# A change to a kernel

A Trainium2 kernel in raw Bass for eight cores. Each change is traced through the code before it is run; then its result is given, and at the end why.

## The inputs

From the reference program:

~~~python
D_MODEL = 1024
BATCH = 16
SEQ = 256
DEPTH = 1
DEC_BATCH = 2
DEC_SEQ = 1024
GRID_W = 64
D_CONV = D_MODEL
CONV_W = 3
DN_HEADS = 8
DN_HEAD_DIM = 128
D_DN = DN_HEADS * DN_HEAD_DIM
DN_CONV_W = 3
CHUNK = 64
D_FF = 2816
N_ADA = 9
N_IN = 3 * D_CONV + 4 * D_DN + 2 * D_MODEL + 4 * DN_HEADS
EPS = 1e-6
POS_BASE = 10000.0
def setup_inputs(seed: int = 0) -> dict:
    key = jax.random.key(seed)
    ks = jax.random.split(key, 32)
    f32 = jnp.float32
    L = DEPTH
    def nrm(k, shape, scale):
        return jax.random.normal(k, shape, f32) * scale
    dt = jnp.exp(jax.random.uniform(ks[18], (L, 2, DN_HEADS), f32, np.log(1e-3), np.log(1e-1)))
    return {
        'x_prompt': nrm(ks[0], (BATCH, SEQ, D_MODEL), 1.0),
        'x_sample': nrm(ks[1], (DEC_BATCH, DEC_SEQ, D_MODEL), 1.0),
        'state_dn_fwd': nrm(ks[2], (DEC_BATCH, L, DN_HEADS, DN_HEAD_DIM, DN_HEAD_DIM), 0.05),
        'state_dn_bwd': nrm(ks[3], (DEC_BATCH, L, DN_HEADS, DN_HEAD_DIM, DN_HEAD_DIM), 0.05),
        'c': nrm(ks[4], (DEC_BATCH, D_MODEL), 1.0),
        'c_ctx': nrm(ks[5], (D_MODEL,), 1.0),
        'ada_w': nrm(ks[6], (L, D_MODEL, N_ADA * D_MODEL), 0.5 * D_MODEL ** -0.5),
        'ada_b': nrm(ks[7], (L, N_ADA * D_MODEL), 0.02),
        'norm_ffn1': 1.0 + nrm(ks[8], (L, D_MODEL), 0.02),
        'ffn1_w_gate': nrm(ks[9], (L, D_MODEL, D_FF), D_MODEL ** -0.5),
        'ffn1_w_up': nrm(ks[10], (L, D_MODEL, D_FF), D_MODEL ** -0.5),
        'ffn1_w_down': nrm(ks[11], (L, D_FF, D_MODEL), D_FF ** -0.5),
        'norm_mix': 1.0 + nrm(ks[12], (L, D_MODEL), 0.02),
        'w_in': nrm(ks[13], (L, D_MODEL, N_IN), D_MODEL ** -0.5),
        'conv_w': nrm(ks[14], (L, CONV_W, D_CONV), CONV_W ** -0.5),
        'conv_out_w': nrm(ks[15], (L, D_CONV, D_MODEL), D_CONV ** -0.5),
        'dn_conv_w': nrm(ks[16], (L, DN_CONV_W, 3 * D_DN), DN_CONV_W ** -0.5),
        'dn_a_log': jnp.log(jax.random.uniform(ks[17], (L, 2, DN_HEADS), f32, 1.0, 16.0)),
        'dn_dt_bias': dt + jnp.log(-jnp.expm1(-dt)),
        'dn_norm_w': 1.0 + nrm(ks[19], (L, DN_HEAD_DIM), 0.02),
        'dn_out_w': nrm(ks[20], (L, D_DN, D_MODEL), D_DN ** -0.5),
        'w_o': nrm(ks[21], (L, D_MODEL, D_MODEL), D_MODEL ** -0.5),
        'norm_ffn2': 1.0 + nrm(ks[22], (L, D_MODEL), 0.02),
        'ffn2_w_gate': nrm(ks[23], (L, D_MODEL, D_FF), D_MODEL ** -0.5),
        'ffn2_w_up': nrm(ks[24], (L, D_MODEL, D_FF), D_MODEL ** -0.5),
        'ffn2_w_down': nrm(ks[25], (L, D_FF, D_MODEL), D_FF ** -0.5),
        'norm_f': 1.0 + nrm(ks[26], (D_MODEL,), 0.02),
    }
~~~

## The kernel

This version passes the check below. Parts that the changes do not touch are left out, as marked.

~~~python
import math
import numpy as np
from contextlib import ExitStack
import concourse.bass as bass
import concourse.mybir as mybir
from concourse.bass_utils import run_bass_kernel_spmd
F32 = mybir.dt.float32
BF16 = mybir.dt.bfloat16
AF = mybir.ActivationFunctionType
ALU = mybir.AluOpType
T = 1024
D = 1024
# ... lines 13 to 15 left out
H = 8
# ... lines 17 to 19 left out
MERGE = (1, 2, 4, 8, 16, 32, 64)
# ... lines 21 to 26 left out
    def up(self, key, by=1):
        self.n += by
        self.table[key] = self.n
        return self.sem, by
    def at(self, key):
        return self.sem, (self.table[key] if self.final else self.table.get(key, 1))
# ... lines 33 to 35 left out
    def wait_ge(self, sem, value):
        if self.past.get(sem.name, 0) < value:
            self.past[sem.name] = value
            self.e.wait_ge(sem, value)
def build_nc(final):
# ... lines 41 to 63 left out
    sf_out = dout("sf", [4, H, 128, 128])
    sb_out = dout("sb", [4, H, 128, 128])
    x_s = nc.dram_tensor("x_s", [D, T], F32, kind="Internal").ap()
    with ExitStack() as es:
        def sb(name, shape, dt):
            return es.enter_context(nc.sbuf_tensor("t_" + name, list(shape), dt))
        def sig(name):
            return Sig(nc, es, name, final)
# ... lines 72 to 74 left out
        ring = [sb(f"ring{i}", [128, 4096], BF16) for i in range(RING)]
        cf = sb("cf", [128, 384], F32)
        cb = sb("cb", [128, 2592], BF16)
        cl = sb("cl", [128, 48], F32)
        PT = sb("PT", [128, 256], F32)
        mod = sb("mod", [128, 72], F32)
        modx = sb("modx", [128, 64], F32)
        scb = sb("scb", [128, NT], BF16)
        sc32 = sb("sc32", [128, NT], F32)
        rstd = sb("rstd", [128, T], F32)
        scr = [sb(f"scr{i}", [128, T], F32) for i in range(2)]
        scrb = [sb(f"scrb{i}", [128, T], BF16) for i in range(2)]
        mx = sb("mx", [128, 64], F32)
# ... lines 88 to 93 stand in the diff
        epsq = sb("epsq", [128, 1], F32)
        tri = [cf[:, 0:128], cf[:, 128:256]]
        ones32 = cf[:, 256:384]
        identb = cb[:, 0:128]
        onesb = cb[:, 128:256]
        neg_y = [cb[:, 256:384], cb[:, 384:512]]
        neg_a = [cb[:, 512:640], cb[:, 640:768]]
        merge = [[cb[:, 768 + (d * 7 + i) * 128:896 + (d * 7 + i) * 128] for i in range(7)] for d in range(2)]
        pst = [es.enter_context(nc.psum_tensor(f"ps{i}", [128, 1024], F32)) for i in range(4)]
        def bank(i):
            return pst[i // 2][:, (i % 2) * 512:(i % 2) * 512 + 512]
# ... lines 105 to 116 left out
        def carve(n, dt=BF16, home="arena"):
            a = (arena if home == "arena" else xbf)[:, place[home]:place[home] + n]
            place[home] += n
            return a.bitcast(F32) if dt == F32 else a
# ... lines 121 to 127 left out
        Yh, Rm, RT, Mh, BEK = [], [], [], [], []
        for d in range(2):
            for lst in (Yh, Rm, RT, Mh, BEK):
                lst.append(tiles8(carve(1024)))
        mi = arena[:, prep:prep + 8192].rearrange("p (j t) -> p j t", j=8)
        rows32 = arena[:, prep:prep + 5120].bitcast(F32)
        fs = arena[:, prep + 5120:prep + 6656].rearrange("p (t n) -> p t n", t=8)
        fsv = fs.rearrange("p t (q s i) -> p t q s i", q=4, s=3)
        Dx = [carve(1024, F32) for _ in range(2)]
        ktok = tiles8(carve(1024))
        zs = carve(1024)
# ... lines 139 to 145 stand in the diff
        uv = carve(2048, home="x").rearrange("p (t n) -> p t n", t=16)
        wT = [tiles8(carve(1024, home="x")) for d in range(2)]
        oacc = rstd
        assert place["arena"] <= arena.shape[1] and place["x"] <= 16384, place
# ... lines 150 to 164 left out
        def over(m_, n):
            return m_.unsqueeze(1).to_broadcast([128, n, 128])
        def t8(ps):
            return ps[:, 0:1024].rearrange("p (t n) -> p t n", t=8)
        def blocks(a, b, k):
            return a.rearrange("p t (n two b) -> p t n two b", two=2, b=b)[:, :, :, k, :]
        def blocks1(a, t, b, k):
            return a[:, t, :].rearrange("p (n two b) -> p n two b", two=2, b=b)[:, :, k, :]
# ... lines 173 to 175 left out
        def flat(a):
            return a.rearrange("p t n -> p (t n)")
# ... lines 178 to 191 left out
        sqb = [flat(ktok), scrb[0][:], scrb[1][:], zs]
        def tail_pair(n):
            return pst[(2 + n) % 3]
        def t4(ps):
            return ps.rearrange("p (t n) -> p t n", t=4)
        ld_c = [sig(f"const_in{i}") for i in range(6)]
        ld_dn = [sig(f"down_in{i}") for i in range(8)]
# ... lines 199 to 205 stand in the diff
        const = sig("constants_set")
        x_pos = sig("x_with_pos")
        ada_mm, mod_done, modx_done = sig("ada_mm"), sig("mod"), sig("modx")
        nsq, nmm, rln, rs = sig("norm_square"), sig("norm_mm"), sig("norm_ln"), sig("rstd")
        na, u_done, u_odd = sig("norm_scaled"), sig("u"), sig("u_odd")
        g_mm, u_mm, sg, hm = sig("gate_mm"), sig("up_mm"), sig("silu_gate"), sig("h")
        dn_mm, xup = sig("down_mm"), sig("x_updated")
        row_mm, row_act, row_dve = sig("rows_mm"), sig("rows_act"), sig("rows_dve")
        st_x = sig("x_spilled")
        pa_mm, pa_act, pa_dve = sig("qkv_mm"), sig("qkv_act"), sig("qkv_dve")
        sq_mm, vt_mm, vt_act = sig("square_sum_mm"), sig("v_turn_mm"), sig("v_turned")
        f_mm, f_act, f_dve = sig("fill_mm"), sig("fill_act"), sig("fill_dve")
# ... lines 218 to 220 left out
        kk_mm, dx_mm, dx_act, ya_dve = sig("kk_mm"), sig("exponent_mm"), sig("exponent_act"), sig("y_and_a")
        tk_dve = sig("k_scaled")
        m_mm, m_dve, r_mm, r_act, rt_mm, rt_act = sig("merge_mm"), sig("merge_dve"), sig("r_mm"), sig("r_act"), sig("rt_mm"), sig("rt_act")
        aside = sig("merge_identity")
        us_mm, u_dve, u_act, w_mm, w_act, w_dve = (
            sig("u_solved_mm"), sig("u_fwd_solved"), sig("u_bwd_solved"), sig("w_solved_mm"), sig("w_fwd_solved"), sig("w_bwd_solved"))
        sc_v, sc_o, sc_s, vn_done, o_act, o_dve, s_new, s_out = (
            sig("scan_v_mm"), sig("scan_o_mm"), sig("scan_s_mm"), sig("v_new"), sig("o_by_act"), sig("o_by_dve"), sig("state"), sig("state_f32"))
        ho_mm, ho_act, ho_dve = sig("out_norm_mm"), sig("out_norm_act"), sig("og")
        yb_mm, mi_b = sig("y_b_mm"), sig("mix_b")
        cv_act, cv_dve = sig("conv_act"), sig("conv_dve")
# ... lines 232 to 284 left out
        def _(e):
# ... lines 286 to 456 left out
            def fill(h, name):
                key = (h, name)
                q.wait_ge(*fill_freed(key))
                b = fill_bank(key)
                if name[0] == "H":
                    f, cols = stack("a", int(name[1]) // 2)[0], half_of("H" + str(int(name[1]) % 2))[0]
                    q.wait_ge(*ld_st.at(h))
                    m_ = e.matmul(b, lhsT=onesb[f, :], rhs=stackR[f, cols], start=True, stop=True)
                elif name == "T":
                    for t in range(8):
                        m_ = e.transpose(b.bitcast(BF16)[:, t * 128:(t + 1) * 128], kq[h][:, t, 0, :], identb)
                elif name == "D":
                    q.wait_ge(*loaded(("ada", 10 + h)))
                    r = slot(("ada", 10 + h))
                    for t_ in range(4):
                        for c in range(8):
                            m_ = e.matmul(b[:, t_:t_ + 1], lhsT=r[:, c * 512 + t_ * 128:c * 512 + (t_ + 1) * 128], rhs=scb[:, c:c + 1], start=(c == 0), stop=(c == 7))
                else:
                    chunk, part = {"C": (("cxab", h), 0), "X": (("cxab", h), 1), "A": (("cxab", h), 2), "B": (("cxab", h), 3),
                                   "Z": (("zg", h - 1), 0), "G": (("zg", h - 1), 1)}[name[0]]
                    q.wait_ge(*loaded(chunk))
                    r = slot(chunk)
                    cols = half_of(name)[0]
                    for c in range(8):
                        m_ = e.matmul(b, lhsT=r[:, part * 1024 + c * 128:part * 1024 + (c + 1) * 128], rhs=uT[:, c, cols], start=(c == 0), stop=(c == 7))
                m_.then_inc(*f_mm.up(key))
            def kk(h, g):
                if g == 0:
                    q.wait_ge(*(w_act.at(h - 1) if h > 0 else pa_dve.at((22, "r"))))
                else:
                    q.wait_ge(*ya_dve.at((h, 1, 0, "a")))
# ... lines 488 to 491 left out
            def exponent(h, g, a):
                for d in range(2):
                    if a == "y":
                        if g == 0:
                            q.wait_ge(*(w_dve.at(h - 1) if h > 0 else pa_dve.at((23, "r"))))
                        else:
                            q.wait_ge(*dx_act.at((h, d, 0, "a")))
                    else:
                        q.wait_ge(*dx_act.at((h, d, g, "y")))
                    e.matmul(bank(2 + d).rearrange("p (q n) -> p q n", q=4), lhsT=identb, rhs=over((neg_y if a == "y" else neg_a)[d], 4), start=True, stop=False)
                q.wait_ge(*ld_st.at(h))
                for p in range(4):
                    t = 4 * g + p
                    for d in range(2):
                        rows = stack(a, d)[2]
# ... lines 507 to 535 stand in the diff
                for d in range(2):
                    q.wait_ge(*m_dve.at((h, d, lv)))
                    q.wait_ge(*aside.at((h, d, lv)))
                    if lv == 6:
                        q.wait_ge(*rt_act.at((h, d, 5)))
                    for t in range(8):
                        i = e.matmul(bank(2 * d + lv % 2)[:, t * 64:(t + 1) * 64], lhsT=Mh[d][:, t, :], rhs=blocks1(RT[d], t, b, 1 - d), start=True, stop=True)
                    i.then_inc(*rt_mm.up((h, d, lv)))
            def solve(h):
                for d in range(2):
                    q.wait_ge(*rt_act.at((h, d, 6)))
# ... lines 547 to 551 left out
                for d in range(2):
                    q.wait_ge(*(u_act if d else u_dve).at(h))
                    q.wait_ge(*tk_dve.at((h, d, "bek")))
                    for t in range(8):
                        i = e.matmul(pst[d][:, t * 128:(t + 1) * 128], lhsT=BEK[d][:, t, :], rhs=RT[d][:, t, :], start=True, stop=True)
                    i.then_inc(*w_mm.up((h, d)))
            def state(h, d, n):
                return s0h[h % 2][:, d, :] if n == 0 else Sbf[(n - 1) % 2][:, d, :]
            def scan_v(h, n):
                if n == 0:
                    q.wait_ge(*w_act.at(h))
                    q.wait_ge(*w_dve.at(h))
                    q.wait_ge(*tk_dve.at((h, 1, "kd")))
# ... lines 565 to 571 stand in the diff
                else:
                    q.wait_ge(*s_new.at((h, 1, n - 1) if n % 2 else (h, n - 1)))
                for d in range(2):
                    i = e.matmul(bank(7)[:, d * 128:(d + 1) * 128], lhsT=wT[d][:, (n, 7 - n)[d], :], rhs=state(h, d, n), start=True, stop=True)
                i.then_inc(*sc_v.up((h, n)))
            def scan_os(h, n):
# ... lines 578 to 581 left out
                i.then_inc(*sc_s.up((h, n)))
# ... lines 583 to 592 left out
            def out_norm(h):
                q.wait_ge(*ho_act.at((h, "sq")))
# ... lines 595 to 598 left out
            for h in range(H):
# ... lines 600 to 603 left out
                for g in range(2):
# ... lines 605 to 608 left out
                    fill(h, ("X0", "X1")[g])
                    if h == 0:
                        v_turn(6 + g)
                    exponent(h, g, "a")
                    if h > 0:
                        scan_os(h - 1, g)
                    if g == 0:
                        fill(h, "C1")
# ... lines 617 to 623 stand in the diff
                    fill(h, "Z0")
                for lv in range(1, 7):
                    merge_m(h, lv)
                    if h > 0:
                        scan_v(h - 1, lv + 1)
                    name = ("Z1", "G0", "G1", "A0", "A1", "B0")[lv - 1]
                    if h > 0 or name[0] not in "ZG":
                        fill(h, name)
# ... lines 632 to 639 left out
            def dn_out(n, heads):
                j = n - 10
                ps, r, c0 = tail_pair(n), slot(("dn_out", j // 4)), (j % 4) * 128
                q.wait_ge(*loaded(("dn_out", j // 4)))
                q.wait_ge(*(ya.at(n - 5) if n < 13 else mi_b.at(n - 13)))
                for half in range(2):
                    for c in heads:
                        q.wait_ge(*ho_dve.at((c, "og")))
# ... lines 648 to 651 left out
            def tail(n):
# ... lines 653 to 658 left out
                ps = tail_pair(n)
                j = (n - 2) % 8
                c0 = (j % 4) * 128
                if n < 2:
                    q.wait_ge(*loaded(("zg", 7)))
                    r = slot(("zg", 7))
                    dense(ps, lambda c: r[:, n * 1024 + c * 128:n * 1024 + (c + 1) * 128], ucol, 8).then_inc(*tl_mm.up(n))
                else:
                    q.wait_ge(*loaded(("conv_out", j // 4)))
                    r = slot(("conv_out", j // 4))
                    dense(ps, lambda c: r[:, c * 512 + c0:c * 512 + c0 + 128], lambda c: zc[:, c, :], 8).then_inc(*ya_mm.up(j))
# ... lines 670 to 697 left out
        def _(e):
# ... lines 699 to 705 left out
            def rstd_of(k, half):
# ... lines 707 to 709 left out
                e.activation(out=rstd[:, c], in_=bank(6 + half), func=AF.Ln, scale=1.0 / D, bias=epsc[:, 0:1]).then_inc(*rln.up((k, half)))
                q.wait_ge(*rln.at((k, half)))
                e.activation(out=rstd[:, c], in_=rstd[:, c], func=AF.Exp, scale=-0.5).then_inc(*rs.up((k, half)))
# ... lines 713 to 775 left out
            def qkv_silu(i):
                q.wait_ge(*pa_dve.at((i, "conv")))
                if i < 16:
                    dst = kq[i % 8][:, :, i // 8, :]
                    e.activation(out=dst, in_=tiles8(scr[i % 2][:]), func=AF.Silu).then_inc(*pa_act.up((i, "silu")))
# ... lines 781 to 784 left out
                else:
                    q.wait_ge(*(sq_mm.at(i - 4) if i < 20 else vt_mm.at(i - 20)))
                    e.activation(out=sqb[i % 4], in_=scr[i % 2][:], func=AF.Silu).then_inc(*pa_act.up((i, "silu")))
            def v_out(h):
                q.wait_ge(*vt_mm.at(h))
                e.activation(out=flat(vtok[h]), in_=bank(7).bitcast(BF16), func=AF.Identity).then_inc(*vt_act.up(h))
            def row_out(a):
                q.wait_ge(*row_mm.at(("fr", a)))
                e.activation(out=fr[a], in_=bank(6).bitcast(BF16)[0:96, :], func=AF.Identity).then_inc(*row_act.up(f"fr{a}"))
            for i in range(25):
# ... lines 795 to 800 left out
                if i == 4:
                    q.wait_ge(*row_dve.at("dt"))
                    e.activation(out=colsT[:, 2, :].rearrange("p (t i) -> p t i", t=8), in_=RP[:, :, 0:16], func=AF.Sigmoid).then_inc(*row_act.up("beta"))
                    e.activation(out=W0, in_=W0, func=AF.Exp).then_inc(*row_act.up("e"))
                    e.activation(out=AL, in_=cl[:, 32:48], func=AF.Exp).then_inc(*row_act.up("al"))
                    q.wait_ge(*row_act.at("e"))
                    e.activation(out=W0, in_=W0, func=AF.Ln, bias=onec[:, 0:1]).then_inc(*row_act.up("sp"))
                elif i == 10:
                    q.wait_ge(*row_dve.at("tg"))
                    e.activation(out=glc[:], in_=bank(7)[:, 384:512].rearrange("p (t i) -> p t i", t=8), func=AF.Exp).then_inc(*row_act.up("glc"))
                    e.activation(out=LB, in_=BM, func=AF.Ln).then_inc(*row_act.up("lb"))
                elif i == 19:
                    q.wait_ge(*sq_mm.at(15))
                    for d in range(2):
                        e.activation(out=LK[:, :, d * 8:d * 8 + 8], in_=bank(6)[:, 0:64].rearrange("p (t i) -> p t i", t=8), func=AF.Ln, bias=epsc[:, 0:1])
                        e.activation(out=LQ[:, :, d * 8:d * 8 + 8], in_=bank(6)[:, 64:128].rearrange("p (t i) -> p t i", t=8), func=AF.Ln, scale=128.0, bias=epsq[:, 0:1]).then_inc(*row_act.up(("lq", d)))
                elif i == 21:
                    q.wait_ge(*row_dve.at("py"))
                    e.activation(out=colsT[:, 0, :].rearrange("p (t i) -> p t i", t=8), in_=Q4[:, :, 2, :], func=AF.Exp).then_inc(*row_act.up("fy"))
                    e.activation(out=colsT[:, 1, :].rearrange("p (t i) -> p t i", t=8), in_=KE, func=AF.Exp).then_inc(*row_act.up("ke"))
# ... lines 821 to 823 left out
            def fill(h, name):
                key = (h, name)
                b = fill_bank(key)
                q.wait_ge(*f_mm.at(key))
                if name == "T":
                    if h == 0:
                        q.wait_ge(*vt_mm.at(4))
                    if h > 0:
                        q.wait_ge(*tk_dve.at((h - 1, 1, "bek")))
                        q.wait_ge(*tk_dve.at((h - 1, 1, "kd")))
                    e.activation(out=flat(ktok), in_=b.bitcast(BF16), func=AF.Identity).then_inc(*f_act.up(key))
                    return
                cols, tt = half_of(name[0] + str(int(name[1]) % 2))
                if name[0] == "H":
                    d = int(name[1]) // 2
                    if h == 0:
                        q.wait_ge(*st_x.at(7))
                    elif h >= 2:
                        q.wait_ge(*sc_o.at((h - 2, 7)))
                    e.activation(out=qd[h % 2][d][:, tt, :], in_=t4(b), func=AF.Exp).then_inc(*f_act.up(key))
                elif name[0] == "Z":
                    if h > 1:
                        q.wait_ge(*ho_dve.at((h - 2, "og")))
                    e.activation(out=zs[:, cols], in_=b, func=AF.Silu).then_inc(*f_act.up(key))
                elif name[0] == "A":
                    q.wait_ge(*kk_mm.at((h, 1)))
                    q.wait_ge(*gc_dve.at((h, 1)))
                    e.activation(out=kq[h][:, tt, 1, :], in_=t4(b), func=AF.Sigmoid).then_inc(*f_act.up(key))
                else:
                    q.wait_ge(*us_mm.at((h - 1, 1)))
                    e.activation(out=vtok[h - 1][:, tt, :], in_=t4(b), func=AF.Sigmoid).then_inc(*f_act.up(key))
            def conv_mid(h):
                q.wait_ge(*f_dve.at((h, "X1")))
# ... lines 857 to 860 left out
                e.activation(out=scr[1][:], in_=scr[0][:], func=AF.Identity, scale=PT[:, 120 + h:121 + h]).then_inc(*cv_act.up((h, "mid")))
            def exponent(h, g, a):
                for d in range(2):
                    q.wait_ge(*dx_mm.at((h, d, g, a)))
                    if a == "a":
                        q.wait_ge(*ya_dve.at((h, d, g, "y")))
                    elif g == 1:
                        q.wait_ge(*ya_dve.at((h, d, 0, "a")))
# ... lines 869 to 874 stand in the diff
                    for d in range(2):
                        q.wait_ge(*r_mm.at((h, d, lv)))
                        e.activation(out=blocks(Rm[d], b, d), in_=bank(2 * d + 1 - lv % 2).rearrange("p (t n b) -> p t n b", t=8, b=b), func=AF.Identity).then_inc(*r_act.up((h, d, lv)))
                for d in range(2):
                    q.wait_ge(*rt_mm.at((h, d, lv)))
                    e.activation(out=blocks(RT[d], b, 1 - d), in_=bank(2 * d + lv % 2).rearrange("p (t n b) -> p t n b", t=8, b=b), func=AF.Identity).then_inc(*rt_act.up((h, d, lv)))
            def u_out(h):
# ... lines 882 to 884 left out
                e.activation(out=uv[:, 8:16, :], in_=t8(pst[1]), func=AF.Identity).then_inc(*u_act.up(h))
            def w_out(h):
                q.wait_ge(*w_mm.at((h, 0)))
                if h > 0:
                    q.wait_ge(*sc_v.at((h - 1, 7)))
                e.activation(out=flat(wT[0]), in_=pst[0][:], func=AF.Identity).then_inc(*w_act.up(h))
            def scan(h, n):
# ... lines 892 to 898 stand in the diff
                e.activation(out=scrb[1][:], in_=oacc[:], func=AF.Square).then_inc(*ho_act.up((h, "sq")))
            def out_rs(h):
                ps = pst[3]
# ... lines 902 to 908 stand in the diff
                    v_out(5)
                for g in range(2):
                    exponent(h, g, "y")
                    if h == 0:
                        v_out(6 + g)
                    exponent(h, g, "a")
                    if h > 0:
# ... lines 916 to 921 stand in the diff
                        fill(h, "H3")
                    if lv == 2:
                        conv_mid(h)
                    name = ("Z0", "Z1", "G0", "G1", "A0", "A1")[lv - 1]
                    if h > 0 or name[0] == "A":
                        fill(h, name)
# ... lines 928 to 936 left out
            for n in range(8):
                scan(7, n)
                if n == 0:
                    q.wait_ge(*tl_mm.at(0))
                    q.wait_ge(*ho_dve.at((6, "og")))
                    e.activation(out=zs, in_=tail_pair(0)[:], func=AF.Silu).then_inc(*tl_act.up(0))
                elif n == 1:
                    q.wait_ge(*tl_mm.at(1))
                    e.activation(out=flat(vtok[7]), in_=tail_pair(1)[:], func=AF.Sigmoid).then_inc(*tl_act.up(1))
# ... lines 946 to 952 left out
        def _(e):
            q = Lane(e)
            def derive_scale(k, normcol):
                e.scalar_tensor_tensor(out=modx[:, k * 8:k * 8 + 8], in0=mod[:, (3 * k + 1) * 8:(3 * k + 2) * 8], scalar=1.0,
                                       in1=PT[:, normcol:normcol + 8], op0=ALU.add, op1=ALU.mult).then_inc(*modx_done.up((k, 0)))
# ... lines 958 to 961 left out
            def ada(g0, g1):
                q.wait_ge(*ada_mm.at(g1 - 1))
                e.tensor_tensor(out=mod[:, g0 * 4:g1 * 4], in0=bank(7)[:, g0 * 4:g1 * 4], in1=PT[:, g0 * 4:g1 * 4], op=ALU.add).then_inc(*mod_done.up(g0))
                q.wait_ge(*mod_done.at(g0))
            def x_update(k, j, half):
                c, m = slice(half * 512, half * 512 + 512), half * 8 + j
                if k == 1:
                    q.wait_ge(*ld_x[j].at(1))
                    q.wait_ge(*wo_mm.at((j, half)))
                    ps = wo_bank(m)
                else:
                    q.wait_ge(*dn_mm.at((k // 2, j, half)))
                    ps = down_bank(k // 2, m)
                e.scalar_tensor_tensor(out=xT[:, j, c], in0=ps, scalar=modx[:, 24 + k * 8 + j:25 + k * 8 + j], in1=xT[:, j, c],
                                       op0=ALU.mult, op1=ALU.add).then_inc(*xup.up((k, j, half)))
            def normed(k, j, half):
                c = slice(half * 512, half * 512 + 512)
                q.wait_ge(*rs.at((k, half)))
# ... lines 980 to 1004 left out
            def up(l, f0, f1):
                if f0 == 0:
                    for half in range(2):
                        c = slice(half * 512, half * 512 + 512)
                        for ft in range(3):
                            key = (l, ft) if half else (l, ft, 0)
                            q.wait_ge(*sg.at(key))
                            q.wait_ge(*u_mm.at(key))
                            e.tensor_tensor(out=hT[:, ft, c], in0=scrb[ft % 2][:, c], in1=first_bank(2 * ft + 1), op=ALU.mult).then_inc(*hm.up(key))
                for ft in range(max(3, f0), f1):
                    q.wait_ge(*sg.at((l, ft)))
                    q.wait_ge(*u_mm.at((l, ft)))
                    e.tensor_tensor(out=hT[:, ft, :], in0=scrb[ft % 2][:], in1=gu_pair(2 * ft + 1)[:], op=ALU.mult).then_inc(*hm.up((l, ft)))
# ... lines 1018 to 1042 left out
            e.tensor_scalar(out=PS_, in0=PS_, scalar1=cl[:, 3:4], scalar2=None, op0=ALU.mult).then_inc(*pos_dve.up("ps"))
            e.tensor_scalar(out=PC_, in0=PC_, scalar1=cl[:, 3:4], scalar2=None, op0=ALU.mult).then_inc(*pos_dve.up("pc"))
            q.wait_ge(*pos_dve.at("pc"))
            for j in range(NT):
# ... lines 1047 to 1054 left out
                e.tensor_tensor(out=xv, in0=xv, in1=src, op=ALU.add).then_inc(*x_pos.up(j))
            q.wait_ge(*ld_c[2].at(0))
            for half in range(2):
                c = slice(half * 512, half * 512 + 512)
                q.wait_ge(*rs.at((0, half)))
# ... lines 1060 to 1064 left out
            for half in range(2):
                c = slice(half * 512, half * 512 + 512)
                for j in range(1, NT, 2):
                    q.wait_ge(*na.at((0, j, half)))
                    e.tensor_scalar(out=uT[:, j, c], in0=xn[:, j, c], scalar1=modx[:, j:j + 1], scalar2=mod[:, j:j + 1], op0=ALU.mult, op1=ALU.add).then_inc(*u_odd.up((0, j, half)))
# ... lines 1070 to 1075 left out
            e.tensor_copy(out=Fb, in_=cl[:, 4:5].to_broadcast([128, 15])).then_inc(*const.up(3))
# ... lines 1077 to 1081 left out
            def taps_left(src, dst, w0, w2, s_, key):
                e.scalar_tensor_tensor(out=dst[:, 1:T], in0=src[:, 0:T - 1], scalar=w0, in1=dst[:, 1:T], op0=ALU.mult, op1=ALU.add).then_inc(*s_.up((*key, "l")))
# ... lines 1084 to 1087 left out
            def taps_right(src, dst, w0, w2, s_, key):
                q.wait_ge(*s_.at((*key, "t")))
                e.scalar_tensor_tensor(out=dst[:, 0:T - 1], in0=src[:, 1:T], scalar=w2, in1=dst[:, 0:T - 1], op0=ALU.mult, op1=ALU.add).then_inc(*s_.up((*key, "r")))
                q.wait_ge(*s_.at((*key, "r")))
                e.tensor_tensor(out=dst[:, 64:1024:64], in0=dst[:, 64:1024:64], in1=tf0, op=ALU.subtract)
                e.tensor_tensor(out=dst[:, 63:1023:64], in0=dst[:, 63:1023:64], in1=tf1, op=ALU.subtract).then_inc(*s_.up((*key, "conv")))
# ... lines 1094 to 1100 left out
            def fill(h, name):
                key = (h, name)
                b = fill_bank(key)
                q.wait_ge(*f_mm.at(key))
                if name == "D":
                    g4 = (10 + h) * 4
                    e.tensor_tensor(out=mod[:, g4:g4 + 4], in0=b[:, 0:4], in1=PT[:, g4:g4 + 4], op=ALU.add).then_inc(*f_dve.up(key))
                    return
                cols = half_of(name)[0]
                if name[0] == "C":
                    q.wait_ge(*(cv_dve.at((h - 1, "conv")) if h > 0 else pa_act.at((22, "silu"))))
                    e.tensor_copy(out=scr[0][:, cols], in_=b).then_inc(*f_dve.up(key))
                    return
                if name[0] == "X":
                    q.wait_ge(*f_dve.at((h, "C" + name[1])))
                    e.tensor_tensor(out=scr[0][:, cols], in0=scr[0][:, cols], in1=b, op=ALU.mult).then_inc(*f_dve.up(key))
                    return
                q.wait_ge(*cv_dve.at((h, "conv")))
                if h == 6:
                    q.wait_ge(*ld_st.at(7))
                e.tensor_tensor(out=zc[:, h, cols], in0=scr[1][:, cols], in1=b, op=ALU.mult).then_inc(*f_dve.up(key))
            def conv_taps(h, part):
                q.wait_ge(*cv_act.at((h, "mid")))
                part(scr[0], scr[1], PT[:, 112 + h:113 + h], PT[:, 128 + h:129 + h], cv_dve, (h,))
            def k_scaled(h, d):
                q.wait_ge(*f_act.at((h, "T")))
                if h > 0:
# ... lines 1128 to 1133 stand in the diff
                    q.wait_ge(*f_act.at((h, ("H1", "H3")[d])))
                    e.tensor_tensor(out=qd[h % 2][d], in0=qd[h % 2][d], in1=kq[h][:, :, 1, :], op=ALU.mult).then_inc(*gc_dve.up((h, d)))
            def y_and_a(h, g, a):
                q.wait_ge(*kk_mm.at((h, g)))
                ps = pst[0][:].rearrange("p (t m n) -> p t m n", t=4, m=2)
                for d in range(2):
                    q.wait_ge(*dx_act.at((h, d, g, a)))
                    dx = Dx[d].rearrange("p (t n) -> p t n", t=4)
                    if a == "y":
                        e.scalar_tensor_tensor(out=Yh[d][:, 4 * g:4 * g + 4, :], in0=ps[:, :, 0, :], scalar=-1.0, in1=dx, op0=ALU.mult, op1=ALU.mult).then_inc(*ya_dve.up((h, d, g, "y")))
                    else:
                        e.tensor_tensor(out=Am[h % 2][d][:, 4 * g:4 * g + 4, :], in0=ps[:, :, 1, :], in1=dx, op=ALU.mult).then_inc(*ya_dve.up((h, d, g, "a")))
            def y_hat(h, g):
                for d in range(2):
# ... lines 1148 to 1167 stand in the diff
            def w_out(h):
                q.wait_ge(*w_mm.at((h, 1)))
                e.tensor_copy(out=flat(wT[1]), in_=pst[1][:]).then_inc(*w_dve.up(h))
            def scan_v(h, n):
                q.wait_ge(*sc_v.at((h, n)))
                e.tensor_tensor(out=vnew, in0=uv[:, n:16 - n:15 - 2 * n, :], in1=bank(7)[:, 0:256].rearrange("p (d n) -> p d n", d=2), op=ALU.subtract).then_inc(*vn_done.up((h, n)))
            def scan_os(h, n):
                q.wait_ge(*sc_s.at((h, n)))
                for d in range(2):
                    t = (n, 7 - n)[d]
                    cur = s0h[h % 2][:, d, :] if n == 0 else Sbf[(n - 1) % 2][:, d, :]
                    nxt = Sbf[n % 2][:, d, :]
                    gl = glc[:, t, d * 8 + h:d * 8 + h + 1]
                    ps = bank(7)[:, 256 + d * 128:384 + d * 128]
                    if n % 2 == 0:
# ... lines 1183 to 1194 stand in the diff
                        q.wait_ge(*o_act.at((h, 3)))
                    acc = pair_of(oacc, n)
# ... lines 1197 to 1203 stand in the diff
            for i in range(24):
                qkv_taps(i)
                if i == 1:
                    q.wait_ge(*row_mm.at("rp"))
                    e.tensor_copy(out=RP, in_=bank(6)[:, 0:256].rearrange("p (t i) -> p t i", t=8)).then_inc(*row_dve.up("rp"))
                    q.wait_ge(*row_dve.at("rp"))
                    e.tensor_tensor(out=W0, in0=RP[:, :, 16:32], in1=cl[:, 16:32].unsqueeze(1).to_broadcast([128, 8, 16]), op=ALU.add).then_inc(*row_dve.up("dt"))
                elif i == 5:
# ... lines 1212 to 1220 left out
                elif i == 20:
# ... lines 1222 to 1224 left out
                    e.scalar_tensor_tensor(out=Q4[:, :, 2, :], in0=LK, scalar=-0.5, in1=GC, op0=ALU.mult, op1=ALU.add).then_inc(*row_dve.up("fy"))
                    e.scalar_tensor_tensor(out=LK, in0=LK, scalar=-0.5, in1=LB, op0=ALU.mult, op1=ALU.add).then_inc(*row_dve.up("lkb"))
# ... lines 1227 to 1229 left out
                    e.tensor_tensor(out=Q4[:, :, 3, :], in0=LK, in1=GC, op=ALU.subtract).then_inc(*row_dve.up("py"))
# ... lines 1231 to 1243 left out
            for h in range(H):
                for g in range(2):
                    if g:
                        fill(h, "C1")
                    y_and_a(h, g, "y")
                    if h > 0:
# ... lines 1250 to 1266 stand in the diff
                    elif lv == 4:
                        conv_taps(h, taps_right)
                    elif lv == 5:
                        fill(h, "D")
                        k_scaled(h, 0)
                    elif lv == 6:
                        k_scaled(h, 1)
                    if h > 0:
                        scan_os(h - 1, lv + 1)
                fill(h, "B0")
# ... lines 1277 to 1284 stand in the diff
            derive_gate(1, 1.0)
            derive_scale(2, 88)
            derive_gate(2, 0.5)
            def mix_a(j):
                q.wait_ge(*ya_mm.at(j))
                e.tensor_tensor(out=tiles8(mi[:, j, :]), in0=kq[j][:, :, 1, :], in1=t8(tail_pair(2 + j)), op=ALU.mult).then_inc(*ya.up(j))
# ... lines 1291 to 1297 left out
            for j in range(NT):
# ... lines 1299 to 1301 left out
                e.tensor_tensor(out=scr[j % 2][:], in0=flat(vtok[j]), in1=tail_pair(10 + j)[:], op=ALU.mult).then_inc(*mi_b.up(j))
                q.wait_ge(*mi_b.at(j))
                e.tensor_tensor(out=mi[:, j, :], in0=mi[:, j, :], in1=scr[j % 2][:], op=ALU.add).then_inc(*mi_a.up(j))
# ... lines 1305 to 1308 left out
        def _(e):
# ... lines 1310 to 1323 left out
            def state(h):
                if h >= 2:
                    q.wait_ge(*sc_o.at((h - 2, 0)))
                    q.wait_ge(*s_new.at((h - 2, 1, 0)))
# ... lines 1328 to 1346 left out
            for d in range(2):
                e.tensor_copy(out=Mh[d], in_=over(identb, 8)).then_inc(*aside.up((0, d, 1)))
            state(0)
            state(1)
            for h in range(H):
# ... lines 1352 to 1354 left out
                for lv in range(1, 6):
                    for d in range(2):
                        q.wait_ge(*rt_mm.at((h, d, lv)))
                        e.tensor_copy(out=stale(Mh[d], MERGE[lv], d), in_=stale(over(identb, 8), MERGE[lv], d)).then_inc(*aside.up((h, d, lv + 1)))
                if h + 1 < H:
                    for d in range(2):
                        q.wait_ge(*rt_mm.at((h, d, 6)))
                        e.tensor_copy(out=blocks(Mh[d], 64, d), in_=blocks(over(identb, 8), 64, d)).then_inc(*aside.up((h + 1, d, 1)))
# ... lines 1363 to 1370 left out
        def _(e):
            q = Lane(e)
            e.dma_start(out=cl[:], in_=cl_in[:, :]).then_inc(*ld_c[1].up(0, 16))
# ... lines 1374 to 1396 left out
            for h in range(H):
                for n4 in range(4):
                    if n4 == 1 and h + 2 < H:
                        q.wait_ge(*f_mm.at((h + 1, "H3")))
                        stacks(h + 2, "y")
                        stacks(h + 2, "a")
                    for d in range(2):
# ... lines 1404 to 1416 stand in the diff
                    e.dma_start(out=y_out[j * 128:(j + 1) * 128, half * 512:(half + 1) * 512], in_=xT[:, j, half * 512:(half + 1) * 512]).then_inc(*st_y.up((j, half), 16))
            q.wait_ge(*st_y.at((7, 1)))
    return nc
def _consts():
# ... lines 1421 to 1445 left out
def kernel(x_prompt, x_sample, state_dn_fwd, state_dn_bwd, c, c_ctx, ada_w, ada_b,
# ... lines 1447 to 1473 left out
    for core in range(8):
# ... lines 1475 to 1495 left out
        cl = np.zeros((128, 48), f32)
# ... lines 1497 to 1518 left out
~~~

## The check

Each version is built for the chip and then run in the instruction-level simulator with its race detector on. The run must end, and the outputs must be finite and agree with the reference within bounds. A version can fail by a data race, a semaphore race, a deadlock, NaN or inf, wrong values, a read of memory that it has not written, or a refusal by the build. The simulator fills memory that was never written with NaN and refuses most reads of bytes that still belong to an earlier tile.

## Change 1, to the kernel above

~~~diff
--- before.py
+++ after.py
@@ -88,6 +88,7 @@
         colsT = sb("colsT", [128, 4, 128], F32)
         stackL = sb("stackL", [128, T], BF16)
         stackR = sb("stackR", [128, T], BF16)
+        So32b = sb("So32b", [128, 2, 128], F32)
         glc = sb("glc", [128, 8, 16], F32)
         onec = sb("onec", [128, 1], F32)
         epsc = sb("epsc", [128, 1], F32)
@@ -139,7 +140,7 @@
         vnew = carve(256).rearrange("p (d n) -> p d n", d=2)
         Sbf = [carve(256).rearrange("p (d n) -> p d n", d=2) for _ in range(2)]
         s0h = [carve(256).rearrange("p (d n) -> p d n", d=2) for _ in range(2)]
-        So32 = carve(512, F32).rearrange("p (d n) -> p d n", d=2)
+        So32 = [carve(512, F32).rearrange("p (d n) -> p d n", d=2), So32b[:]]
         Am = [[tiles8(carve(1024, home="x")) for d in range(2)] for b in range(2)]
         qd = [[tiles8(carve(1024, home="x")) for d in range(2)] for b in range(2)]
         kd = [[tiles8(carve(1024, home="x")) for d in range(2)] for b in range(2)]
@@ -199,7 +200,7 @@
         ld_x = [sig(f"x_in{i}") for i in range(8)]
         w_in_slot = [sig(f"weights_in_slot{i}") for i in range(RING)]
         ld_s0 = [sig(f"state_in{i}") for i in range(2)]
-        st_state = [sig(f"state_out{i}") for i in range(2)]
+        st_state = [[sig(f"state_out{d}_{i}") for i in range(2)] for d in range(2)]
         st_y = sig("y_out")
         silu_c, cond = sig("silu_cond"), sig("cond")
         pos_act, pos_dve = sig("pos_act"), sig("pos_dve")
@@ -507,29 +508,27 @@
                         i = e.matmul(bank(2 + d)[:, p * 128:(p + 1) * 128], lhsT=stackL[rows, t * 128:(t + 1) * 128], rhs=stackR[rows, t * 128:(t + 1) * 128], start=False, stop=(p == 3))
                         if p == 3:
                             i.then_inc(*dx_mm.up((h, d, g, a)))
+            def first_r(h):
+                for d in range(2):
+                    q.wait_ge(*ya_dve.at((h, d, "rt")))
+                    q.wait_ge(*dx_act.at((h, d, 1, "a")))
+                    for t in range(8):
+                        i = e.transpose(bank(2 + d).bitcast(BF16)[:, t * 128:(t + 1) * 128], RT[d][:, t, :], identb)
+                    i.then_inc(*m_mm.up((h, d, 0)))
             def merge_m(h, lv):
                 for d in range(2):
-                    if lv == 0:
-                        q.wait_ge(*ya_dve.at((h, d, 1, "yh")))
+                    q.wait_ge(*r_act.at((h, d, lv - 1)))
+                    if lv == 1:
                         q.wait_ge(*ya_dve.at((h, 1, 1, "a")))
-                        q.wait_ge(*dx_act.at((h, 1, 1, "a")))
-                    elif lv == 1:
-                        q.wait_ge(*m_dve.at((h, d, 0)))
-                    else:
-                        q.wait_ge(*r_act.at((h, d, lv - 1)))
                     for t in range(8):
-                        if lv == 0:
-                            i = e.matmul(pst[d][:, t * 128:(t + 1) * 128], lhsT=Yh[d][:, t, :], rhs=identb, start=True, stop=True)
-                        else:
-                            i = e.matmul(bank(2 * d + lv % 2)[:, t * 64:(t + 1) * 64], lhsT=Yh[d][:, t, :], rhs=blocks1(Rm[d], t, MERGE[lv], d), start=True, stop=True)
+                        i = e.matmul(bank(2 * d + lv % 2)[:, t * 64:(t + 1) * 64], lhsT=Yh[d][:, t, :], rhs=blocks1(Rm[d], t, MERGE[lv], d), start=True, stop=True)
                     i.then_inc(*m_mm.up((h, d, lv)))
             def merge_r(h, lv):
                 b = MERGE[lv]
                 if lv < 6:
                     for d in range(2):
                         q.wait_ge(*m_dve.at((h, d, lv)))
-                        if lv > 1:
-                            q.wait_ge(*rt_act.at((h, d, lv - 1)))
+                        q.wait_ge(*(rt_act.at((h, d, lv - 1)) if lv > 1 else ya_dve.at((h, d, "rt"))))
                         for t in range(8):
                             i = e.matmul(bank(2 * d + 1 - lv % 2)[:, t * 64:(t + 1) * 64], lhsT=RT[d][:, t, :], rhs=blocks1(Mh[d], t, b, d), start=True, stop=True)
                         i.then_inc(*r_mm.up((h, d, lv)))
@@ -565,7 +564,7 @@
                     q.wait_ge(*ld_s0[h % 2].at(h))
                     if h > 0:
                         q.wait_ge(*s_new.at((h - 1, 7)))
-                        q.wait_ge(*ho_dve.at((h - 1, "n")))
+                        q.wait_ge(*ho_act.at((h - 1, "rs")))
                     else:
                         q.wait_ge(*vt_act.at(7))
                         q.wait_ge(*row_act.at("fr0"))
@@ -617,7 +616,7 @@
                     else:
                         fill(h, "H0")
                         fill(h, "H1")
-                merge_m(h, 0)
+                first_r(h)
                 fill(h, "H2")
                 fill(h, "H3")
                 if h > 0:
@@ -869,6 +868,10 @@
                     elif h > 0:
                         q.wait_ge(*ya_dve.at((h - 1, d, 1, "a")))
                     e.activation(out=Dx[d], in_=bank(2 + d), func=AF.Exp).then_inc(*dx_act.up((h, d, g, a)))
+            def first_r(h):
+                for d in range(2):
+                    q.wait_ge(*m_mm.at((h, d, 0)))
+                    e.activation(out=flat(Rm[d]), in_=bank(2 + d).bitcast(BF16), func=AF.Identity).then_inc(*r_act.up((h, d, 0)))
             def merge_r(h, lv):
                 b = MERGE[lv]
                 if lv < 6:
@@ -892,7 +895,7 @@
                 if n < 4:
                     q.wait_ge(*sc_o.at((h, n)))
                     if h > 0:
-                        q.wait_ge(*ho_dve.at((h - 1, "n")))
+                        q.wait_ge(*ho_dve.at((h - 1, "og")))
                     e.activation(out=pair_of(oacc, n), in_=bank(6)[:, 0:256].rearrange("p (t n) -> p t n", t=2), func=AF.Identity).then_inc(*o_act.up((h, n)))
             def out_sq(h):
                 q.wait_ge(*o_dve.at((h, 7)))
@@ -902,7 +905,8 @@
                 q.wait_ge(*ho_mm.at(h))
                 e.activation(out=ps[:], in_=ps[:], func=AF.Ln, scale=1.0 / 128, bias=epsc[:, 0:1]).then_inc(*ho_act.up((h, "ln")))
                 q.wait_ge(*ho_act.at((h, "ln")))
-                e.activation(out=ps[:], in_=ps[:], func=AF.Exp, scale=-0.5).then_inc(*ho_act.up((h, "rs")))
+                q.wait_ge(*cv_dve.at((min(h + 1, 7), "conv")))
+                e.activation(out=scr[0][:], in_=ps[:], func=AF.Exp, scale=-0.5).then_inc(*ho_act.up((h, "rs")))
             for h in range(H):
                 fill(h, "T")
                 if h == 0:
@@ -916,6 +920,7 @@
                         scan(h - 1, g)
                 fill(h, "H0")
                 fill(h, "H1")
+                first_r(h)
                 for lv in range(1, 7):
                     if lv == 1:
                         fill(h, "H2")
@@ -1128,6 +1133,9 @@
                     q.wait_ge(*w_mm.at((h - 1, d)))
                 e.tensor_tensor(out=BEK[d], in0=ktok, in1=colv(0, d * 8 + h), op=ALU.mult).then_inc(*tk_dve.up((h, d, "bek")))
             def k_decayed(h, d):
+                q.wait_ge(*f_act.at((h, "T")))
+                if h >= 2:
+                    q.wait_ge(*sc_s.at((h - 2, 7)))
                 e.tensor_tensor(out=kd[h % 2][d], in0=ktok, in1=colv(1, d * 8 + h), op=ALU.mult).then_inc(*tk_dve.up((h, d, "kd")))
             def decays(h):
                 for d in range(2):
@@ -1148,20 +1156,18 @@
                     t = slice(4 * g, 4 * g + 4)
                     q.wait_ge(*ya_dve.at((h, d, g, "y")))
                     e.tensor_tensor(out=Yh[d][:, t, :], in0=Yh[d][:, t, :], in1=over(identb, 4), op=ALU.add).then_inc(*ya_dve.up((h, d, g, "yh")))
-                for d in range(2):
-                    q.wait_ge(*ya_dve.at((h, d, g, "yh")))
-                    e.tensor_tensor(out=RT[d][:, t, :], in0=Yh[d][:, t, :], in1=over(merge[1 - d][0], 4), op=ALU.mult).then_inc(*ya_dve.up((h, d, g, "rt")))
+            def first_rt(h):
+                for d in range(2):
+                    q.wait_ge(*ya_dve.at((h, d, 1, "yh")))
+                    e.tensor_tensor(out=RT[d], in0=Yh[d], in1=over(merge[1 - d][0], 8), op=ALU.mult).then_inc(*ya_dve.up((h, d, "rt")))
             def merge_m(h, lv):
+                b = MERGE[lv]
                 for d in range(2):
                     q.wait_ge(*m_mm.at((h, d, lv)))
-                    if lv == 0:
-                        e.tensor_tensor(out=Rm[d], in0=t8(pst[d]), in1=over(merge[d][0], 8), op=ALU.mult).then_inc(*m_dve.up((h, d, 0)))
-                    else:
-                        b = MERGE[lv]
-                        if lv == 1:
-                            q.wait_ge(*aside.at((h, d, 1)))
-                        e.tensor_tensor(out=blocks(Mh[d], b, d), in0=bank(2 * d + lv % 2).rearrange("p (t n b) -> p t n b", t=8, b=b),
-                                        in1=blocks(over(merge[d][lv], 8), b, d), op=ALU.mult).then_inc(*m_dve.up((h, d, lv)))
+                    if lv == 1:
+                        q.wait_ge(*aside.at((h, d, 1)))
+                    e.tensor_tensor(out=blocks(Mh[d], b, d), in0=bank(2 * d + lv % 2).rearrange("p (t n b) -> p t n b", t=8, b=b),
+                                    in1=blocks(over(merge[d][lv], 8), b, d), op=ALU.mult).then_inc(*m_dve.up((h, d, lv)))
             def u_out(h):
                 q.wait_ge(*us_mm.at((h, 0)))
                 e.tensor_copy(out=uv[:, 0:8, :], in_=t8(pst[0])).then_inc(*u_dve.up(h))
@@ -1183,12 +1189,12 @@
                         e.scalar_tensor_tensor(out=nxt, in0=cur, scalar=gl, in1=ps, op0=ALU.mult, op1=ALU.add).then_inc(*s_new.up((h, d, n)))
                     else:
                         k = h * 4 + n // 2
-                        if k > 0:
-                            q.wait_ge(*st_state[d].at(k - 1))
-                        e.scalar_tensor_tensor(out=So32[:, d, :], in0=cur, scalar=gl, in1=ps, op0=ALU.mult, op1=ALU.add).then_inc(*s_out.up((d, k)))
+                        if k > 1:
+                            q.wait_ge(*st_state[d][k % 2].at(k - 2))
+                        e.scalar_tensor_tensor(out=So32[k % 2][:, d, :], in0=cur, scalar=gl, in1=ps, op0=ALU.mult, op1=ALU.add).then_inc(*s_out.up((d, k)))
                 if n % 2 == 1:
                     q.wait_ge(*s_out.at((1, h * 4 + n // 2)))
-                    e.tensor_scalar(out=Sbf[n % 2], in0=So32, scalar1=cl[:, 5:6], scalar2=None, op0=ALU.mult).then_inc(*s_new.up((h, n)))
+                    e.tensor_scalar(out=Sbf[n % 2], in0=So32[(h * 4 + n // 2) % 2], scalar1=cl[:, 5:6], scalar2=None, op0=ALU.mult).then_inc(*s_new.up((h, n)))
                 if n >= 4:
                     q.wait_ge(*sc_o.at((h, n)))
                     if n == 4:
@@ -1197,7 +1203,7 @@
                     e.tensor_tensor(out=acc, in0=acc, in1=bank(6)[:, 0:256].rearrange("p (t n) -> p t n", t=2), op=ALU.add).then_inc(*o_dve.up((h, n)))
             def out_norm(h):
                 q.wait_ge(*ho_act.at((h, "rs")))
-                e.scalar_tensor_tensor(out=oacc[:], in0=oacc[:], scalar=cl[:, 0:1], in1=pst[3][:], op0=ALU.mult, op1=ALU.mult).then_inc(*ho_dve.up((h, "n")))
+                e.scalar_tensor_tensor(out=oacc[:], in0=oacc[:], scalar=cl[:, 0:1], in1=scr[0][:], op0=ALU.mult, op1=ALU.mult).then_inc(*ho_dve.up((h, "n")))
                 q.wait_ge(*ho_dve.at((h, "n")))
                 q.wait_ge(*(f_act.at((h + 1, "Z1")) if h < 7 else tl_act.at(0)))
                 e.tensor_tensor(out=kq[h][:, :, 0, :], in0=tiles8(oacc[:]), in1=tiles8(zs), op=ALU.mult).then_inc(*ho_dve.up((h, "og")))
@@ -1250,17 +1256,24 @@
                         scan_v(h - 1, g)
                     if not g:
                         fill(h, "C0")
-                    fill(h, ("X0", "X1")[g])
-                    y_and_a(h, g, "a")
-                    y_hat(h, g)
+                        fill(h, "X0")
+                        y_and_a(h, g, "a")
+                        y_hat(h, g)
+                    else:
+                        y_hat(h, g)
+                        first_rt(h)
+                        fill(h, "X1")
+                        y_and_a(h, g, "a")
                     if h > 0:
                         scan_os(h - 1, g)
-                merge_m(h, 0)
+                k_decayed(h, 0)
                 for lv in range(1, 7):
                     merge_m(h, lv)
                     if h > 0:
                         scan_v(h - 1, lv + 1)
-                    if lv == 2:
+                    if lv == 1:
+                        k_decayed(h, 1)
+                    elif lv == 2:
                         decays(h)
                     elif lv == 3:
                         conv_taps(h, taps_left)
@@ -1277,8 +1290,6 @@
                 u_out(h)
                 fill(h, "B1")
                 w_out(h)
-                for d in range(2):
-                    k_decayed(h, d)
                 if h > 0:
                     out_norm(h - 1)
             q.wait_ge(*f_dve.at((7, "D")))
@@ -1404,13 +1415,14 @@
                         k = h * 4 + n4
                         q.wait_ge(*s_out.at((d, k)))
                         seg = n4 if d == 0 else 3 - n4
-                        e.dma_start(out=(sf_out, sb_out)[d][seg, h], in_=So32[:, d, :]).then_inc(*st_state[d].up(k, 16))
+                        e.dma_start(out=(sf_out, sb_out)[d][seg, h], in_=So32[k % 2][:, d, :]).then_inc(*st_state[d][k % 2].up(k, 16))
             q.wait_ge(*sc_o.at((7, 7)))
             q.wait_ge(*st_x.at(7))
             for j in range(NT):
                 e.dma_start(out=xT[:, j, :], in_=x_s[j * 128:(j + 1) * 128, :]).then_inc(*ld_x[j].up(1, 16))
             for d in range(2):
-                q.wait_ge(*st_state[d].at(31))
+                q.wait_ge(*st_state[d][0].at(30))
+                q.wait_ge(*st_state[d][1].at(31))
             for half in range(2):
                 for j in range(NT):
                     q.wait_ge(*yt_done.at((j, half)))
~~~

### Trace

1. Hunks in order.
- `So32b`: new SBUF tensor, 2*128*4 = 1024 bytes per partition; `So32` becomes a list of two; `st_state` becomes four semaphores.
- PE: `first_r` transposes `RT[d]` into bank 2+d; `merge_m` loses level 0; `merge_r` level 1 waits on `ya_dve` "rt".
- PE `scan_v` n=0: `ho_dve` "n" becomes `ho_act` "rs".
- ACT: `first_r` copies bank 2+d to `Rm[d]`; `scan` waits "og"; `out_rs` writes `scr[0]`.
- DVE: `k_decayed` gains waits and moves earlier; `first_rt` replaces the per-g RT product; level 0 of `merge_m` goes; `So32[k % 2]`; `out_norm` reads `scr[0]`; `y_hat` and `first_rt` at g=1 go ahead of `X1` and "a".
- State-out DMAs and final waits follow the slots.

2. So32. For h=0, n=1, k=0 writes slot 0; n=3, k=1 writes slot 1; neither waits. k=2 waits `st_state[d][0].at(0)` = 16, k=3 waits slot 1 at 16, k=31 waits slot 1 for k=29 at 15*16 = 240. Each slot/direction semaphore has at most one DMA in flight, because DMA k waits `s_out.at((d, k))`, which follows the wait for k-2. That is the one-semaphore-per-slot form the Trainium skill's DMA page asks for. The DVE's `Sbf` read of slot k-2 is ahead of the rewrite and is covered by the DVE's `s_out` wait at (1, k-1), raised by a DVE instruction after that read; the `s_out` wait at (1, k) makes the inputs of slot k's read visible. Final waits 30 and 31 are 256 on each slot, all DMAs of each. Closed. The carve still is 256 fp32, and `So32b[:]` has the same [128,2,128] shape.

3. `first_r`, value. Old `Rm` was the transpose of `Yh` times `merge[d][0]`; the new one is the transpose of `Yh*merge[1-d][0]`. These agree when the two directions' masks are transposes of each other. The constants are left out, but `R` and `RT` updating complementary blocks (`d` and `1 - d`) needs exactly that relation. The transpose is bf16 in and out: 8*128*2 = 2048 bytes, one bank, even contiguous runs, so each element lands at its address by the PSUM page of the Trainium skill.

4. `first_r`, banks. Does bank 2+d still hold exponents? PE waits `dx_act.at((h, d, 1, "a"))`, the last ACT read. `merge_m` level 1 writes bank 1 (d=0) and 3 (d=1). Bank 1 was read by `y_and_a` through `pst[0]`; the wait `ya_dve.at((h, 1, 1, "a"))` closes it. Bank 3 is released by `r_act.at((h, 1, 0))`. `merge_r` level 1 writes its `r_mm` products into banks 0 and 2: bank 0 by the same "a" wait, bank 2 by `r_act.at((h, 0, 0))`; its `rt_mm` products return to banks 1 and 3 after `m_dve.at((h, d, 1))`. Level 2 returns to banks 0 and 2 after `r_act.at((h, d, 1))`. Closed.

5. `RT`, `Yh`, `Rm` hazards. `first_rt` overwrites `RT[d]`, which head h-1 read in its `w` matmuls; DVE `w_out(h-1)` waited `w_mm.at((h-1, 1))`, after d=0 in PE order. `first_rt` waits "yh" of g=1, whose count lies above g=0's. PE's level 1 read of `Yh` follows the "rt" and "a" waits. ACT's `Rm` write waits `m_mm` (h,d,0), a later count than all of head h-1's readers. ACT's later write to `RT` waits `rt_mm`, which PE posts after the transposes. Closed. `m_dve` (h,d,0) is no longer raised; each printed wait on it is gone or now at lv>=1.

6. Order cycle? DVE at g=1: C1, "y", scan_v, `y_hat`, `first_rt`, X1, "a", scan_os. PE: X1, exponent "a", scan_os, H0, H1, `first_r`, H2, H3. ACT: exponents, scan, H0, H1, `first_r`, H2, H3. "rt" needs only "y"; ACT's "a" exponential needs "y" and PE's exponent; PE's `first_r` needs "rt" and that exponential. ACT takes `first_r` before H2 in the same order as PE issues them. No cycle among printed lines.

7. `k_decayed` early. It reads `ktok`, written by ACT "T": new wait `f_act.at((h, "T"))`. For h=0 `colsT[:, 1, :]` comes from ACT's "ke" at i=21; the ACT queue is strict FIFO and "T" follows it, with its increment on completion. `kd[h % 2]` was read by head h-2: wait `sc_s.at((h - 2, 7))`, which PE issues at lv 6 of iteration h-1, so no stall cycle. Next head's "T" waits both (h-1,1,"bek") and "kd"; "kd" now counts lower, and "bek" covers the later reader. PE's `scan_v` wait on "kd" is now weak, yet `w_dve.at(h)` beside it is late on DVE and covers `decays` too.

8. `kd` lives in the x region. Sizes there: Am 4096, qd 4096, kd 4096, uv 2048, wT 2048, sum 16384, so it starts at 0; `kd[0]` starts at column 8192, in `xT` block 4. Is the spill to `x_s` complete when `k_decayed(0, 0)` writes? Formerly `decays(0)` came first and waited on ACT's H fills, which wait `st_x.at(7)`. Now `k_decayed(0, 0)` precedes `decays(0)`, and "T" comes before those fills. `k_decayed(0, 1)` is covered by `m_mm` level 1 behind ACT's `first_r`, after H0. For d=0, `Am[0]`, written earlier by the same DVE in "a" of g=0, lies in `xT` block 0, so the unchanged code must already hold the DVE behind a spill wait. `st_x` is one semaphore for eight DMAs, and a wait below the full count would not name which block landed; every printed wait uses `at(7)`. That wait's own line is among those left out, so this stays the residual risk.

9. `scr[0]` for the norm. ACT `out_rs(h)` runs in iteration h+1 after scan n=7 of head h (lv 6), and waits `cv_dve` (h+1,"conv"), raised by taps_right at lv 4. So no cycle, and the taps have finished reading `scr[0]`, as has `conv_mid`, whose "mid" the taps wait for. For h up to 5 the next writer is DVE's C0 of head h+2, and the DVE's own wait on `ho_dve` (h,"n") inside `out_norm(h)` covers the read before it; for h=6 it is ACT's `out_rs(7)`, behind ACT's wait for (6,"og"). For h=7, `min` gives conv 7, already done; `mi_b` at j=0 writes `scr[0]` after dn_out, which needs (7,"og"). Inputs `oacc` and `scr[0]` are both full-partition fp32 SBUF, legal.

10. PSUM after the norm. DVE no longer reads `pst[3]`; its last reader is ACT's Exp, so "rs" is the right release for `scan_v` (bank 7) and the scan outputs (bank 6). `oacc` is overwritten by ACT in `scan(h, n<4)` after "og", which follows "n" and reads `oacc`. "og" waits `f_act` (h,"Z1"), issued an iteration earlier on ACT; no cycle.

11. Weighing. No printed line shows an unordered access, a cycle or a wrong value. The space total cannot be formed, with growth of 1 KiB. The riskiest new access is `k_decayed(0, 0)` into `xT`'s bytes, whose closing wait is inferred from `Am`'s earlier write on the same queue; next is the transpose into bank 2+d, closed by `dx_act.at((h, d, 1, "a"))`. The forecast is a pass.

Verdict before the run: it passes the check (chance of passing: 80 in 100).

### Result

The version passed the check. It also gave the right result on a Trainium2 chip.

## Why change 1 passed

A near version failed with a semaphore race:

~~~text
SemaphoreRace: DVE (I-11810) waits for semaphore $128 s_state_out0 >= 16, which can be met by SP (I-13609) (incremented it to 16) and also by SP (I-13622) (incremented it to 32): on hardware the wait may pass after either.
~~~

From that version to this one:

~~~diff
--- before.py
+++ after.py
@@ -201,5 +201,5 @@
         w_in_slot = [sig(f"weights_in_slot{i}") for i in range(RING)]
         ld_s0 = [sig(f"state_in{i}") for i in range(2)]
-        st_state = [sig(f"state_out{i}") for i in range(2)]
+        st_state = [[sig(f"state_out{d}_{i}") for i in range(2)] for d in range(2)]
         st_y = sig("y_out")
         silu_c, cond = sig("silu_cond"), sig("cond")
@@ -1191,5 +1191,5 @@
                         k = h * 4 + n // 2
                         if k > 1:
-                            q.wait_ge(*st_state[d].at(k - 2))
+                            q.wait_ge(*st_state[d][k % 2].at(k - 2))
                         e.scalar_tensor_tensor(out=So32[k % 2][:, d, :], in0=cur, scalar=gl, in1=ps, op0=ALU.mult, op1=ALU.add).then_inc(*s_out.up((d, k)))
                 if n % 2 == 1:
@@ -1416,5 +1416,5 @@
                         q.wait_ge(*s_out.at((d, k)))
                         seg = n4 if d == 0 else 3 - n4
-                        e.dma_start(out=(sf_out, sb_out)[d][seg, h], in_=So32[k % 2][:, d, :]).then_inc(*st_state[d].up(k, 16))
+                        e.dma_start(out=(sf_out, sb_out)[d][seg, h], in_=So32[k % 2][:, d, :]).then_inc(*st_state[d][k % 2].up(k, 16))
             q.wait_ge(*sc_o.at((7, 7)))
             q.wait_ge(*st_x.at(7))
@@ -1422,5 +1422,6 @@
                 e.dma_start(out=xT[:, j, :], in_=x_s[j * 128:(j + 1) * 128, :]).then_inc(*ld_x[j].up(1, 16))
             for d in range(2):
-                q.wait_ge(*st_state[d].at(31))
+                q.wait_ge(*st_state[d][0].at(30))
+                q.wait_ge(*st_state[d][1].at(31))
             for half in range(2):
                 for j in range(NT):
~~~

The easiest place to break was the doubled `So32`. With two slots the DVE waits only for state DMA k-2 before rewriting slot k % 2, so DMAs k-2 and k-1 of one direction can both be in flight.

The near version kept one semaphore per direction and waited `st_state[d].at(k - 2)`. For k=2 that is 16 on `s_state_out0`. The message says exactly this: `>= 16` can be met by SP (I-13609) or by SP (I-13622); by their counts these are the direction-0 DMAs of k=0 and k=1. The skill's DMA page gives the chip's reason: each DMA adds its 16 in parts from engines that finish independently, so two DMAs in flight can fill one count together.

The line that holds is `q.wait_ge(*st_state[d][k % 2].at(k - 2))`, with `.up(k, 16)` on the same slot's semaphore. DMA k waits `s_out.at((d, k))`, and that write follows the wait for k-2, so each of the four semaphores has one DMA in flight. The end waits cover both slots, `at(30)` and `at(31)`, each 256.

The former kernel waited k-1 before every write after the first, so one semaphore per direction sufficed there.

The trace in hindsight. The forecast was right. Step 2 decided it: one DMA in flight per slot semaphore, with 16 for k=2 and k=3, 240 for k=31 and 256 at the end, all of which recount.

Step 4 holds, "bank 2 by `r_act.at((h, 0, 0))`" included: `first_r` puts d=0 in bank 2, ACT's read of it posts that count, and `merge_r` writes d=1 there at level 1 only after it.

Step 8 rested on left-out lines for the spill wait, and step 3 inferred the mask relation from left-out constants. The passing run, correct on the chip too, removes the doubt about the masks' values; the detector reported no race on the early `kd` write. The line holding that write is still not printed.

To carry over. When a single buffer drained by DMA becomes two slots and the reuse wait moves from k-1 to k-2, check that each slot has its own completion semaphore, or that DMAs which share one are never in flight together, and that the final waits cover every slot.
